# A change to a kernel

A Trainium2 kernel in raw Bass. Each change is traced through the code before it is run; then its result is given, and at the end why.

## The inputs

From the reference program:

~~~python
D_MODEL = 1024
BATCH = 1
SEQ = 128
DEPTH = 4
DEC_BATCH = 1
DEC_SEQ = 128
PAST_LEN = 128
GRID_W = 64
N_MIXERS = 3
N_DN = (DEPTH + 2) // 3
N_SC = (DEPTH + 1) // 3
N_NA = DEPTH // 3
N_DENSE = (DEPTH + 1) // 2
N_MOE = DEPTH // 2
DN_DK = 128
DN_DV = 128
DN_HEADS = D_MODEL // DN_DK
DN_CONV = 3
DN_CHUNK = 64
SC_CONV = 3
NA_HD = 64
NA_HEADS = D_MODEL // NA_HD
WIN_H = 8
WIN_W = 16
NA_QB = WIN_W
NA_KB = 2 * WIN_W
D_FF = 2816
N_EXPERTS = 8
TOP_K = 2
D_FF_EXPERT = 1408
EPS = 1e-6
NEG_INF = -1e30
kernel_name = "hybrid_diffusion_trunk_step"
~~~

The reference program's inputs, by name, type and shape:

~~~text
x_prompt: float32 [1, 128, 1024]
x_sample: float32 [1, 128, 1024]
state_dn: float32 [1, 2, 2, 8, 128, 128]
cache_na_k: float32 [1, 1, 16, 128, 64]
cache_na_v: float32 [1, 1, 16, 128, 64]
c: float32 [1, 1024]
c_ctx: float32 [1024]
ada_w: float32 [4, 1024, 6144]
ada_b: float32 [4, 6144]
norm_mix: float32 [4, 1024]
norm_ffn: float32 [4, 1024]
dn_w_in: float32 [2, 1024, 4096]
dn_w_ab: float32 [2, 1024, 32]
dn_conv: float32 [2, 3, 3072]
dn_a_log: float32 [2, 2, 8]
dn_dt_bias: float32 [2, 2, 8]
dn_norm: float32 [2, 128]
dn_w_out: float32 [2, 1024, 1024]
sc_w_in: float32 [1, 1024, 3072]
sc_conv: float32 [1, 3, 1024]
sc_w_out: float32 [1, 1024, 1024]
na_w_qkv: float32 [1, 1024, 3072]
na_q_norm: float32 [1, 64]
na_k_norm: float32 [1, 64]
na_rpb: float32 [1, 16, 15, 31]
na_w_out: float32 [1, 1024, 1024]
ff_w_gu: float32 [2, 1024, 5632]
ff_w_down: float32 [2, 2816, 1024]
moe_router: float32 [2, 1024, 8]
moe_w_gu: float32 [2, 8, 1024, 2816]
moe_w_down: float32 [2, 8, 1408, 1024]
~~~

## The kernel

This version passes the check below. Parts that the changes do not touch are left out, as marked.

~~~python
from contextlib import ExitStack
import numpy as np
import concourse.bass as bass
from concourse import mybir
ALU = mybir.AluOpType
ACT = mybir.ActivationFunctionType
AX = mybir.AxisListType
F32 = mybir.dt.float32
P = 128
DM = 1024
KC = DM // P
T = 128
# ... lines 13 to 17 left out
DFF, DFE, NE, TOP_K = 2816, 1408, 8, 2
# ... lines 19 to 22 left out
SLOTS = 11
SLOT = 3072
SCR = {"dn": 5, "na": 3}
LEV = 6
HB = 64
CAP, SMALL_CAP, BLK, PW = 96, 64, 32, 352
PIECES_OF, SPARE = 4, KC * PW
PAIR = CAP + SMALL_CAP
STEPS, QUARTER = 3, 256
EXTRA = 5
NARROW = NE - 1
ROUND_CAP = [CAP, SMALL_CAP, CAP, SMALL_CAP, CAP, SMALL_CAP, CAP] + [P] * (1 + EXTRA + 1)
COLS = NE + EXTRA + 1
RND = NE + EXTRA
assert len(ROUND_CAP) == COLS
CAND = 3 * NE
KIND = ["dn", "sc", "na", "dn"]
# ... lines 40 to 44 left out
def shape_constants():
# ... lines 46 to 49 left out
    c[:, C_RCAP:C_RCAP + COLS] = ROUND_CAP[:NARROW] + [0] * (COLS - NARROW)
# ... lines 51 to 70 left out
N_IN = {"dn": 16, "sc": 12, "na": 12}
# ... lines 72 to 95 left out
class Plan:
    def __init__(self):
        self.first, self.slot, self.before, self.arrived = [], [], [], []
        self.scratch, self.scratch_before, self.moe_slot, self.moe_before = {}, {}, {}, {}
        self.ada = {}
        holder, landed, ptr, held, k = [None] * SLOTS, [0] * SLOTS, 0, [], 0
        def add(n, dmas):
            nonlocal ptr
            for _ in range(n):
# ... lines 105 to 110 left out
                holder[ptr] = ("unit", len(self.slot) - 1)
                ptr = (ptr + 1) % SLOTS
        for l in range(DEPTH):
# ... lines 114 to 133 left out
            else:
                self.moe_slot[l] = [(ptr + j) % SLOTS for j in range(SLOTS)]
                self.moe_before[l] = [holder[x] for x in self.moe_slot[l]]
                for j, x in enumerate(self.moe_slot[l]):
                    holder[x] = ("moe", j)
            self.first.append(f)
PLAN = Plan()
DN_LAYERS = [l for l in range(DEPTH) if KIND[l] == "dn"]
def trunk(nc, a, outs):
    y_p, y_s, new_dn, new_k, new_v = outs
    with ExitStack() as ctx:
# ... lines 145 to 148 left out
        ring = sb("ring", [P, SLOTS, SLOT])
# ... lines 150 to 164 left out
        y_rows = nc.dram_tensor("y_rows", (RND * P, DM), F32, kind="Internal").ap()
        rpad = nc.dram_tensor("rpb_rows", (NH * 3, GRID_W * 127), F32, kind="Internal").ap()
# ... lines 167 to 183 left out
        def scratch(l, off, *dims):
            s0, n = PLAN.scratch[l], SCR[KIND[l]]
            v = ring[:, s0:s0 + n, :].rearrange("p s n -> p (s n)")[:, off:off + int(np.prod(dims))]
            assert off + int(np.prod(dims)) <= n * SLOT
# ... lines 188 to 194 left out
        xtok = wk(0, 2, DM)
# ... lines 196 to 199 left out
        h_tok = wk(0, 2, DM)
# ... lines 201 to 203 left out
        y_e, y_w, y_m = wk(6464, STEPS, QUARTER), wk(6464, DM), wk(6464, 512)
        y_lo, y_hi = wk(7552, 2, DM), hT[:].rearrange("p a b -> p (a b)").rearrange("p (g n) -> p g n", g=2)
# ... lines 206 to 218 left out
        order_e = wk(9880, COLS).bitcast(mybir.dt.int32)
        rounds = wk(9894, 1).bitcast(mybir.dt.int32)
# ... lines 221 to 231 left out
        na_vtok = wk(W4, 2, DM)
# ... lines 233 to 237 left out
                                                    sem("rpb_rows"), sem("bias_in"))
        state_out = [sem("state_out0"), sem("state_out1")]
        kv_out, y_out = sem("kv_out"), sem("y_out")
        unit_done = sem("unit_done")
        p_pro, p_ss, p_gu, p_ab, p_at = (sem("p_" + n) for n in ("pro", "ss", "gu", "ab", "at"))
        d_ae, d_ar = sem("d_ae"), sem("d_ar")
        piece_in = [sem(f"piece_in{b}") for b in range(BUFS)]
        d_pan, p_as = sem("d_pan"), sem("p_as")
        p_l2, p_vt, p_kt, p_ct, p_fin = (sem("p_" + n) for n in ("l2", "vt", "kt", "ct", "fin"))
        p_gc, p_kk, p_ks, p_w, p_ut, p_y, p_z, p_tz, p_o = (
            sem("p_" + n) for n in ("gc", "kk", "ks", "w", "ut", "y", "z", "tz", "o"))
        p_last = sem("p_last")
        p_s, p_pt, p_av = sem("p_s"), sem("p_pt"), sem("p_av")
        d_chain, d_pro, d_x, d_h, d_prod, d_act, d_mix, d_conv, d_l2, d_vt, d_kt, d_ct = (
            sem("d_" + n) for n in ("chain", "pro", "x", "h", "prod", "act", "mix", "conv", "l2",
                                    "vt", "kt", "ct"))
        d_z = sem("d_z")
        d_bias = sem("d_bias")
        d_gate, d_fin, d_nx = sem("d_gate"), sem("d_fin"), sem("d_nx")
        d_dec, d_qd, d_m, d_r0, d_v, d_t, d_q = (sem("d_" + n) for n in ("dec", "qd", "m", "r0", "v", "t", "q"))
        d_max, d_p, d_pt = (sem("d_" + n) for n in ("max", "p", "pt"))
        a_chain, a_pro, a_sq, a_rs, a_h, a_pj, a_sl, a_silu, a_l2sq, a_l2n, a_l2r, a_gate = (
            sem("a_" + n) for n in ("chain", "pro", "sq", "rs", "h", "pj", "sl", "silu", "l2sq", "l2n", "l2r", "gate"))
        a_dec, a_qe, a_ut, a_y, a_z, a_o = (sem("a_" + n) for n in ("dec", "qe", "ut", "y", "z", "o"))
        a_exp, a_pt, a_mix = (sem("a_" + n) for n in ("exp", "pt", "mix"))
        o_z, filled = sem("o_z"), sem("filled")
        moe_in = [sem(f"moe_in{x}") for x in range(SLOTS + 1)]
        moe = {n: sem(f"m_{n}") for n in
             ("p_gu", "p_tr", "p_dn", "p_ga", "p_ht", "p_rt", "p_yt", "p_td",
              "a_silu", "a_at", "a_y", "a_xg", "a_ht", "a_lg", "a_lo",
              "d_act", "d_y", "d_g", "d_xg", "d_ht", "d_sel", "d_np", "d_lg", "d_idx", "d_yt", "y_out", "o_but",
              "p_bt", "p_sc", "a_bt", "d_bk", "d_yr", "d_res",
              "lo_in", "hi_in0", "hi_in1")}
        ctx.enter_context(nc.allow_non_contiguous_dma("weight panels and small parameters"))
        PAIRS = H // 2
        NA_ACC = 7
        NA_PANELS = [1, 3, 2, 2, 0, 3, 3, 2, 0, 0]
        NA_WARM = [0, 0, 0, 0, 0, 0, 0, 0, 0, 5]
        NA_DONE, NA_TURN = (3, 7), (4, 8)
        assert sum(NA_PANELS) == NA_CORE
        PJ0 = {0: 0, 1: 12, 2: 20, 3: 32}
        SL0 = {0: 0, 3: 12}
        L20 = {0: 0, 2: 12, 3: 20}
        VT0, KT0 = {0: 0, 2: 4, 3: 8}, {0: 0, 2: 2, 3: 4}
        MIX0 = {0: 0, 1: 4, 3: 8}
        SMALL = {0: 48, 1: 64, 3: 112}
        FFN0 = {0: 0, 2: 22}
        FB = [0, 1, 7]
        GATE, UP, DOWN, SPARES = [0, 1, 2, 3], [4, 5, 6, 7], [8, 9, 10], SLOTS
        DN_ORDER = [0, 1, 6, 7, 2, 3, 4, 5, 8, 9, 10]
        DN_SLOT = [DN_ORDER[0:3], DN_ORDER[3:6], DN_ORDER[6:9]]
        LANDED = {j: 16 for j in GATE + UP} | {8: 32, 9: 32, 10: 32, SPARES: 48}
# ... lines 290 to 295 stand in the diff
            return 2 * per * (hd // 2) + 2 * k + hd % 2 + 1
        def head(l, j, p):
            h = 2 * j + p
            return h, 2 * (j % 2) + p, H * DN_LAYERS.index(l) + h, 3 * p + 2 * (j % 2), 6 + p
        def ps4(b):
            return ps[:, b, :].rearrange("p (c n) -> p c n", c=4)
        def sv(i, *dims):
            n = int(np.prod(dims))
            v = sm[:, i, 0:n]
            if len(dims) == 1:
                return v
            names = "abcd"[:len(dims)]
            return v.rearrange("p (%s) -> p %s" % (" ".join(names), " ".join(names)),
                               **dict(zip(names, dims)))
        DTB, EXPA, U_, BCP, MAX0, AU, EX, LN1, EB, G_, B1, BETA, GC, TG, EG, KD, NEG_EG, BKD = range(18)
        LG, CMB, MX4, GQ, SEL, MX = range(18, 24)
        def AT(l, p): return scratch(l, 2560 * p, 4, P)
        def QD(l, p): return scratch(l, 2560 * p + 512, 4, P)
        def TT(l, p): return scratch(l, 2560 * p + 1024, 4, P)
        def UT(l, p): return scratch(l, 2560 * p + 1536, 2, 4, HB)
        def UTF(l, p): return scratch(l, 2560 * p + 1536, 8 * HB)
        ROWS_OF = [slice(0, HB), slice(HB, P)]
        def crossed_d(h):
            return 1 - (h // 2) % 2
        def crossing(p):
            return 3 * p + 1
        def t_at(h, c):
            return c % 2 + (0 if c // 2 == crossed_d(h) else 2)
        def MM(l, p): return scratch(l, 2560 * p + 2048, 4, P)
        def MW(l, p): return scratch(l, 2560 * p + 2048, 4, HB)
        def S0(l): return scratch(l, 10240, 2, H, P)
        def STG(l, p): return scratch(l, 12288 + 256 * p, 2, P)
        def QE(l, p): return scratch(l, 12800 + 256 * p, 2, P)
        def R0(l, p): return scratch(l, 13824 + 256 * p, 2, P)
        def VS(l, p): return scratch(l, 14848 + 256 * p, 2, P)
        def ROWS512(l, core=False):
            if KIND[l] == "na" and not core:
                return scratch(l, 4096, 512)
            return hT[:, 4:6, :].rearrange("p k n -> p (k n)") if core else scratch(l, 4608, 512)
        def CB(l, b): return scratch(l, 520 * b, 2, 2, 130)
        def CY(l, b): return scratch(l, 1040 + 512 * b, 2, NT)
        def SQ(l, b): return scratch(l, (7168 if KIND[l] == "na" else 2560) + 512 * b, 512)
        def RS(l, b): return scratch(l, (8192 if KIND[l] == "na" else 3584) + 512 * b, 512)
        def SS(p): return scratch(2, 4096 + 768 * p, 2, 384)
        def PT(p): return scratch(2, 5632 + 768 * p, 2, 384)
        kctok, vctx, kctxT = scratch(2, 0, NH * HD), scratch(2, 1024, NH, HD), scratch(2, 2048, KC, P)
        ktok_na = scratch(2, 3072, NH * HD)
        def pair(t, w):
            return t[:, 2 * w:2 * w + 2, :].rearrange("p c n -> p (c n)")
        block = ctx.enter_context(nc.Block())
        @block.sync
        def _(sp):
            sp.dma_start(cst[:, 0:C_TF], a["consts"][:, 0:C_TF]).then_inc(consts_in, 16)
            sp.dma_start(xtok[:, 0, :], a["x_prompt"][0]).then_inc(x_in, 16)
            sp.dma_start(xtok[:, 1, :], a["x_sample"][0]).then_inc(x_in, 16)
            done = [0]
# ... lines 352 to 355 left out
            def free(kind, m):
                if kind == "moe":
                    sp.wait_ge(moe["p_dn"], done[0] * 4 + (m - 11 if m in DOWN else 0))
                elif kind == "unit":
                    sp.wait_ge(unit_done, m + 1)
                elif m == 1:
                    sp.wait_ge(a_mix, KC)
                    sp.wait_ge(kv_out, 32)
                else:
                    sp.wait_ge(d_mix, 4 if m == 0 else 12)
                    for out in state_out:
                        sp.wait_ge(out, 64 if m == 0 else 128)
            def panel(n, w, n0, width):
                slot_free(n)
                dst = ring[:, PLAN.slot[n], 0:KC * width].rearrange("p (k n) -> p k n", k=KC)
                sp.dma_start(dst, w[:, n0:n0 + width].rearrange("(k p) n -> p k n", p=P)) \
                    .then_inc(slot_in[PLAN.slot[n]], 16)
            def rows(i):
                n, k = PLAN.ada[i], i % ADA_K
                l, t = ORDER[i // ADA_K] // ADA_T, ORDER[i // ADA_K] % ADA_T
                slot_free(n)
                sp.dma_start(ring[:, PLAN.slot[n], 0:2048],
                             a["ada_w"][l, k * P:(k + 1) * P, 2048 * t:2048 * (t + 1)]) \
                    .then_inc(slot_in[PLAN.slot[n]], 16)
            def ffn_unit(s, landed, gate, up, down):
                g = ring[:, s, 0:KC * P].rearrange("p (k n) -> p k n", k=KC)
                v = ring[:, s, KC * P:2 * KC * P].rearrange("p (k n) -> p k n", k=KC)
                sp.dma_start(g, gate).then_inc(landed, 16)
                sp.dma_start(v, up).then_inc(landed, 16)
                sp.dma_start(ring[:, s, 2 * KC * P:SLOT], down).then_inc(landed, 16)
            for l in range(DEPTH):
                f = PLAN.first[l]
                w_in, w_out = {"dn": (a["dn_w_in"][l // 3], a["dn_w_out"][l // 3]),
                               "sc": (a["sc_w_in"][0], a["sc_w_out"][0]),
                               "na": (a["na_w_qkv"][0], a["na_w_out"][0])}[KIND[l]]
                for name, i in sequence(l):
                    if (l, name, i) == (0, "in", 0):
                        sp.dma_start(cst[:, C_TF:NCONST], a["consts"][:, C_TF:NCONST]).then_inc(consts_in, 16)
                    if name == "ada":
                        rows(i)
                    elif name == "in":
                        c = 4 * (i % 3) + i // 3 if KIND[l] == "sc" else i
                        panel(f["in"][i], w_in, 256 * c, 256)
                    else:
                        panel(f["out"][i], w_out, 256 * i, 256)
                n0 = f["ffn"]
                def dense(it, j):
                    gu, dn = a["ff_w_gu"][l // 2], a["ff_w_down"][l // 2]
                    c = it * DFE + j * P
                    ffn_unit(PLAN.slot[n0 + j], slot_in[PLAN.slot[n0 + j]],
                             gu[:, bass.ds(c, P)].rearrange("(k p) n -> p k n", p=P),
# ... lines 407 to 440 stand in the diff
                        dense(0, j)
                    with sp.Fori(1, DFF // DFE) as it:
                        for j in range(SLOTS):
                            sp.wait_ge(unit_done, it * SLOTS + (n0 + j - SLOTS + 1))
                            dense(it, j)
                else:
# ... lines 447 to 464 stand in the diff
            sp.dma_start(y_p[0], xtok[:, 0, :]).then_inc(y_out, 16)
            sp.wait_ge(d_fin, 4)
            sp.dma_start(y_s[0], xtok[:, 1, :]).then_inc(y_out, 16)
            sp.wait_ge(y_out, 32)
        @block.gpsimd
        def _(po):
            def rows(k, r0, src):
                po.dma_start(prow[r0:r0 + src.shape[0], k, 0:src.shape[1]], src).then_inc(par_in, 16)
            for l in range(DEPTH):
                rows(l, 0, a["ada_b"][l].rearrange("(n p) -> n p", p=P))
                rows(l, 48, a["norm_mix"][l].rearrange("(n p) -> n p", p=P))
                rows(l, 56, a["norm_ffn"][l].rearrange("(n p) -> n p", p=P))
            for l in DN_LAYERS:
                for j in range(3):
                    rows(4 + l, 24 * j, a["dn_conv"][l // 3, j].rearrange("(n p) -> n p", p=P))
                rows(4 + l, 72, a["dn_norm"][l // 3:l // 3 + 1])
            for j in range(3):
                rows(5, 8 * j, a["sc_conv"][0, j].rearrange("(n p) -> n p", p=P))
            for half in range(2):
                for r, nm in enumerate(("na_q_norm", "na_k_norm")):
                    po.dma_start(prow[r:r + 1, 6, half * HD:(half + 1) * HD], a[nm]).then_inc(par_in, 16)
            def dn_small(j):
                po.dma_start(wab[:], a["dn_w_ab"][j].rearrange("(k p) n -> p k n", p=P)).then_inc(small_in, 16)
                po.dma_start(arow[0:1, 0:16], a["dn_a_log"][j:j + 1].rearrange("o d h -> o (d h)")) \
                    .then_inc(small_in, 16)
                po.dma_start(arow[0:1, 16:32], a["dn_dt_bias"][j:j + 1].rearrange("o d h -> o (d h)")) \
                    .then_inc(small_in, 16)
            def dn_states(l):
                i, j = DN_LAYERS.index(l), l // 3
                if isinstance(PLAN.scratch_before[l], int):
                    po.wait_ge(unit_done, PLAN.scratch_before[l] + 1)
                for d in range(2):
                    po.dma_start(S0(l)[:, d], a["state_dn"][0, j, d].rearrange("h k v -> k h v")) \
                        .then_inc(s0_in, 16)
                for h in range(H):
                    po.wait_ge(a_o, H * i + h + 1)
                    po.dma_start(new_dn[0, j, :, h].rearrange("d k v -> k d v"), STG(l, h % 2)) \
                        .then_inc(state_out[h % 2], 16)
            def ffn_panels(l):
                base = PIECE0[l]
                po.wait_ge(d_h, 8 * (2 * l + 2))
                po.wait_ge(a_h, 8 * (2 * l + 2))
                for n in range(PIECES[l]):
                    x, k, h = n // (2 * ADA_K), n // 2 % ADA_K, n % 2
                    third, b = ORDER[FFN_ADA[l][x]], (base + n) % BUFS
                    c = 2048 * (third % ADA_T) + 1024 * h
                    if n >= BUFS:
                        po.wait_ge(d_pan, 2 * (base + n - BUFS + 1))
                    po.dma_start(piece[b], a["ada_w"][third // ADA_T, k * P:(k + 1) * P, c:c + 1024]) \
                        .then_inc(piece_in[b], 16)
            dn_small(0)
            po.memset(tick[0:1, :], 0.0).then_inc(moe["y_out"], 64)
            done = [0]
            def experts(l):
                i = l // 2
                def fetch(dst, x, landed):
                    for g in range(2):
# ... lines 522 to 527 stand in the diff
                po.wait_ge(moe["o_but"], i + 1)
# ... lines 529 to 534 stand in the diff
            for h in range(NH):
                po.dma_start(rpb_sb[3 * h:3 * h + 3, 48:79], a["na_rpb"][0, h, WIN_H - 2:WIN_H + 1, :]) \
                    .then_inc(rpb_in, 16)
            po.wait_ge(rpb_in, 16 * NH)
            po.dma_start(rpad.rearrange("r (c u) -> r c u", u=127),
                         rpb_sb[0:48, None, :].to_broadcast([48, GRID_W, 127])).then_inc(rpb_rows, 16)
            dn_states(0)
            for x in range(RND):
                r0 = ROUND_CAP[x] if x < NARROW else 0
                po.dma_start(y_rows[P * x + r0:P * (x + 1), :], a["x_prompt"][0, r0:P]).then_inc(filled, 16)
            po.dma_start(rout[:], a["moe_router"][0].rearrange("(k p) n -> p k n", p=P)).then_inc(small_in, 16)
            ffn_panels(0)
            experts(1)
            assert PLAN.scratch_before[2] == "moe"
            po.wait_ge(d_x, 16)
            po.wait_ge(rpb_rows, 16)
            for r in range(2):
                for r2 in range(2):
                    src = bass.AP(rpad.tensor, (r2 - r + 1) * GRID_W * 127 + 63,
                                  [[126, GRID_W], [3 * GRID_W * 127, NH], [1, GRID_W]])
                    po.dma_start(na_bias[r * GRID_W:(r + 1) * GRID_W, :, r2 * GRID_W:(r2 + 1) * GRID_W],
                                 src).then_inc(bias_in, 16)
            po.dma_start(kctok.rearrange("p (h d) -> p h d", h=NH),
                         a["cache_na_k"][0, 0].rearrange("h l d -> l h d")).then_inc(ctx_in, 16)
            po.dma_start(vctx, a["cache_na_v"][0, 0].rearrange("h l d -> l h d")).then_inc(ctx_in, 16)
            po.wait_ge(d_vt, VT0[2] + 4)
            po.dma_start(new_v[0, 0].rearrange("h t d -> t h d"),
                         na_vtok[:, 0, :].rearrange("p (h d) -> p h d", h=NH)).then_inc(kv_out, 16)
            po.wait_ge(d_kt, KT0[2] + 2)
            po.dma_start(new_k[0, 0].rearrange("h t d -> t h d"),
                         ktok_na.rearrange("p (h d) -> p h d", h=NH)).then_inc(kv_out, 16)
            po.wait_ge(kv_out, 32)
            dn_small(1)
            ffn_panels(2)
            dn_states(3)
            po.dma_start(rout[:], a["moe_router"][1].rearrange("(k p) n -> p k n", p=P)).then_inc(small_in, 16)
            experts(3)
            for out in state_out:
                po.wait_ge(out, 8 * H * len(DN_LAYERS))
        @block.tensor
        def _(pe):
            def mm(out, lhsT, rhs, start=True, stop=True, **kw):
                return pe.matmul(out, lhsT, rhs, start=start, stop=stop, **kw)
            def arrive(n):
                pe.wait_ge(slot_in[PLAN.slot[n]], PLAN.arrived[n])
            pe.wait_ge(consts_in, 16)
            pe.wait_ge(x_in, 32)
            for b in range(4):
                for k in range(2):
                    for g in range(2):
                        c = 2 * b + k
                        ins = pe.transpose(ps[:, 2 + b, (2 * k + g) * P:(2 * k + g + 1) * P],
# ... lines 587 to 598 left out
            def ada(acc, tr=None, buf=None):
# ... lines 600 to 604 left out
                elif k == 0 and ada_turned[0] < i // ADA_K:
                    ada_turn(tr, buf)
                arrive(n)
                for q in range(4):
                    ins = mm(ps[32 * q:32 * q + 2, acc, :], csil[:, :, k],
                             ring[:, PLAN.slot[n], 512 * q:512 * q + 512], k == 0, k == ADA_K - 1)
                ins.then_inc(unit_done, 1)
# ... lines 612 to 620 left out
            def project(n, b, rhs, s=None, between=None):
                arrive(n)
                w = ring[:, PLAN.slot[n], 0:KC * 256].rearrange("p (k n) -> p k n", k=KC)
# ... lines 624 to 632 left out
                ins.then_inc(unit_done, 1)
            def out_proj(l):
                def mixed(k):
                    if KIND[l] == "na":
                        pe.wait_ge(a_mix, k + 1)
                    elif k % 2 == 0:
                        pe.wait_ge(d_mix, MIX0[l] + k // 2 + 1)
# ... lines 640 to 642 left out
                w = ring[:, PLAN.slot[n], 0:KC * 256].rearrange("p (k n) -> p k n", k=KC)
# ... lines 644 to 650 left out
                ins.then_inc(unit_done, 1)
# ... lines 652 to 660 left out
            def deltanet(l):
# ... lines 662 to 696 left out
                for w in range(16):
                    if 2 <= w < 14:
                        pe.wait_ge(a_pj, PJ0[l] + w - 1)
                    elif w >= 14:
# ... lines 701 to 707 left out
                    elif w == 12:
# ... lines 709 to 711 left out
                    elif w == 13:
# ... lines 713 to 715 left out
                    elif w == 14:
# ... lines 717 to 761 left out
                def blocks():
                    for c in range(4):
                        for b in range(2):
                            yield c, slice(HB * b, HB * b + HB)
# ... lines 766 to 794 left out
                def s_w(lev):
                    def f(h, w, hd, X, Y):
# ... lines 797 to 800 left out
                        for (c, r, x), (c2, r2) in zip(crossed(h), straight(h)):
                            at = HB * (c % 2)
                            mm(ps[x, crossing(h % 2), at:at + HB], AT(l, w)[r, c, r], t_of(h, w, c, r))
                            ins = mm(ps[r2, X, at:at + HB], AT(l, w)[r2, c2, r2], t_of(h, w, c2, r2))
# ... lines 805 to 835 left out
                lo, hi = slice(0, HB), slice(HB, P)
# ... lines 837 to 906 left out
            def attention(l):
# ... lines 908 to 931 left out
                for w in range(12):
# ... lines 933 to 937 left out
                    elif w == 9:
                        v_turned(0)
                    elif w == 10:
# ... lines 941 to 943 left out
                    elif w == 11:
# ... lines 945 to 951 left out
                def scores(j):
                    if j >= 2:
                        pe.wait_ge(a_exp, j - 1)
                    for hh in range(2):
                        r, b = slice(64 * hh, 64 * hh + 64), 2 * (j % 2) + hh
# ... lines 957 to 971 left out
                def values(j):
# ... lines 973 to 977 left out
                    for hh in range(2):
                        r, h = slice(64 * hh, 64 * hh + 64), 2 * j + hh
                        c = slice(h * HD, (h + 1) * HD)
# ... lines 981 to 1003 left out
            done = [0]
            def experts(l):
                s, i, q0 = 2 * l + 1, l // 2, done[0]
# ... lines 1007 to 1033 left out
                def landed(q, j):
                    pe.wait_ge(moe_in[j], q * LANDED[j] + LANDED[j])
                def piece_of(j):
                    return ring[:, PLAN.moe_slot[l][j], 0:SPARE].rearrange("p (k n) -> p k n", k=KC)
                def down_rows(c):
                    j = [x for x in range(3) if c in DN_SLOT[x]][0]
                    at = DN_SLOT[j].index(c) * DM
                    return ring[:, PLAN.moe_slot[l][DOWN[j]], at:at + DM]
                def quarter(c, g):
                    if c in DN_ORDER[9:]:
                        return ring[:, PLAN.moe_slot[l][4 * (c - DN_ORDER[9]) + g], SPARE:SLOT]
                    return down_rows(c)[:, QUARTER * g:QUARTER * (g + 1)]
                def down_landed(q, n):
                    for j, first in ((8, 0), (9, 3), (10, 6), (SPARES, 9)):
                        if n == first:
                            landed(q, j)
                def down_done(ins, n):
                    if n in (2, 5, 8, 10):
                        ins.then_inc(moe["p_dn"], 1)
                def columns(q, slots, s, bank, x_of):
# ... lines 1054 to 1061 left out
                    ins.then_inc(moe["p_gu"], 2 if s == 2 else 1)
# ... lines 1063 to 1070 left out
                def down(q, n0, n1, turned, first):
                    pe.wait_ge(moe["a_at"], q * 4 + turned)
                    if n0 == 0 and not first:
                        pe.wait_ge(moe["a_y"], q)
                        pe.wait_ge(moe["d_y"], q)
                    for n in range(n0, n1):
                        down_landed(q, n)
                        for b in range(STEPS):
                            lhsT = ma_T[:, P * n + BLK * b:P * n + BLK * (b + 1)]
                            for g in range(4):
                                ins = mm(ps[BLK * g:BLK * (g + 1), 4 + b // 2, QUARTER * (b % 2):QUARTER * (b % 2 + 1)],
                                         lhsT, quarter(DN_ORDER[n], g), n == 0 and b % 2 == 0, n == 10,
                                         skip_group_check=True)
                        down_done(ins, n)
                def columns_small(q, slots, bank):
# ... lines 1086 to 1093 left out
                    ins.then_inc(moe["p_gu"], 2)
# ... lines 1095 to 1105 left out
                def down_small(q, s):
# ... lines 1107 to 1110 left out
                    for n in (range(4, 11) if s else range(4)):
                        c = DN_ORDER[n]
                        down_landed(q, n)
                        at = c * P if c < 6 else (c - 6) * P + HB
                        for h in ((0, 1) if n >= 9 else (None,)):
                            for b in range(2):
                                for x in range(2):
                                    t = 2 * x + b
                                    w = down_rows(c)[:, 512 * x:512 * x + 512] if h is None else quarter(c, 2 * x + h)
                                    y = slice(0, 512) if h is None else slice(QUARTER * h, QUARTER * (h + 1))
                                    ins = mm(ps[BLK * t:BLK * (t + 1), 4 + x, y], ma_T[:, at + BLK * b:at + BLK * (b + 1)],
# ... lines 1122 to 1134 left out
                def whole(q, j, bank, gi=None):
# ... lines 1136 to 1143 left out
                    ins.then_inc(moe["p_gu"], 1)
# ... lines 1145 to 1183 left out
                def down_wide(q, n0, n1, turned):
# ... lines 1185 to 1188 left out
                    def part(n, x):
# ... lines 1190 to 1193 left out
                        for h in range(2):
                            ins = mm(ps[:, 4 + x, QUARTER * h:QUARTER * (h + 1)], lhsT, quarter(c, 2 * x + h), False, n == 10,
# ... lines 1196 to 1202 left out
                    if n1 == 11:
                        down_landed(q, 9)
                        for x in range(2):
                            part(9, x)
                            part(10, x).then_inc(moe["p_td" if x == 0 else "p_dn"], 1)
# ... lines 1208 to 1233 left out
                def body(q, upcoming, first=False):
# ... lines 1235 to 1245 left out
                    down(q, 0, 2, 1, first)
                    turn(q, 2, (2, 3, 4, 5), 4)
                    down(q, 2, 4, 2, first)
# ... lines 1249 to 1252 left out
                    down(q, 4, 8, 3, first)
# ... lines 1254 to 1256 left out
                    down(q, 8, 11, 4, first)
# ... lines 1258 to 1266 left out
                for p in range(NARROW // 2):
                    small(q0 + (2 * p + 1), n0 + (p + 1))
                    body(q0 + (2 * p + 2), n0 + (p + 2) if p < NARROW // 2 - 1 else None)
                pe.wait_ge(moe["d_np"], i + 1)
                n_last = pe.value_load(rounds[0:1, 0:1], min_val=1, max_val=1 + EXTRA)
                with pe.Fori(0, n_last) as r:
                    wide(q0 + NARROW + r)
                done[0] = pe.snap(q0 + n_last + NARROW)
            def ffn(l):
                n0, c0 = PLAN.first[l]["ffn"], FFN0[l]
                revs = DFF // DFE
                def gate_up(it, j, first, between=None):
# ... lines 1279 to 1282 left out
                    w = ring[:, PLAN.slot[n], 0:2 * KC * P].rearrange("p (v k n) -> p v k n", v=2, k=KC)
# ... lines 1284 to 1292 left out
                    ins.then_inc(p_gu, 1)
                def down(it, j, start=False, stop=False):
                    pe.wait_ge(d_act, it * SLOTS + (c0 + j + 1))
                    w = ring[:, PLAN.slot[n0 + j], 2 * KC * P:SLOT]
                    for k in range(KC):
                        ins = mm(ps[:, 2 + k // 2, (k % 2) * NT:(k % 2 + 1) * NT], w[:, k * P:(k + 1) * P],
                                 act_s[:, j % 3, :], start and k % 2 == 0, stop, skip_group_check=True)
                        if stop and k in (1, 3, 5):
                            ins.then_inc(p_last, 1)
                    return ins.then_inc(unit_done, 1)
# ... lines 1303 to 1310 left out
                for n in range(SLOTS * revs):
# ... lines 1312 to 1314 left out
                    if n > 0:
                        down((n - 1) // SLOTS, (n - 1) % SLOTS, start=n == 1)
                down(revs - 1, SLOTS - 1, stop=True)
            for l in range(DEPTH):
# ... lines 1319 to 1329 left out
                {"dn": deltanet, "sc": shortconv, "na": attention}[KIND[l]](l)
# ... lines 1331 to 1340 left out
        def _(act):
# ... lines 1342 to 1352 left out
            def norm(s):
                act.preload_act_table_set("natural_log_exp_and_others")
                for b in range(4):
                    if s % 4 == 0 and s > 0:
                        act.wait_ge(moe["d_res"], done[0] * 4 + (b + 1 - 7 * s))
                    elif s > 0:
# ... lines 1359 to 1363 left out
                link(f(rstd[:], ps[:, 7, 0:NT], ACT.Ln, scale=1.0 / DM, bias=eps[:, 0:1]))
# ... lines 1365 to 1389 left out
            def deltanet(l):
# ... lines 1391 to 1394 left out
                for w in range(13):
                    if w < 12:
                        act.wait_ge(unit_done, u[w] + 1)
# ... lines 1398 to 1448 left out
                def s_o(h, w, hd, X, Y):
                    act.wait_ge(p_o, hd + 1)
                    if hd >= 2:
                        act.wait_ge(state_out[h % 2], 16 * (hd // 2))
# ... lines 1453 to 1472 left out
            def shortconv(l):
                u = PLAN.first[l]["in"]
                for j in range(4):
                    if j >= 2:
                        act.wait_ge(d_mix, MIX0[l] + j - 1)
                    for part, t in ((0, sc_b), (1, sc_c)):
                        act.wait_ge(unit_done, u[3 * j + part] + 1)
                        f(t[:, j % 2].rearrange("p c n -> p (c n)"), ps[:, (3 * j + part) % 2, :],
                          ACT.Copy).then_inc(a_pj, 1)
            def attention(l):
                u = PLAN.first[l]["in"]
                dest = [pair(t, w) for t in (qT, kT, mixT) for w in range(4)]
                for w in range(12):
                    act.wait_ge(unit_done, u[w] + 1)
# ... lines 1487 to 1525 left out
            done = [0]
            def experts(l):
                i, q0 = l // 2, done[0]
# ... lines 1529 to 1539 left out
                def gated(q, bank, col, step, n=1):
                    act.wait_ge(moe["p_gu"], q * 8 + step)
                    f(ma[:, col:col + PW], ps[:, bank, 0:PW], ACT.Silu).then_inc(moe["a_silu"], n)
                def gated_small(q, s):
                    act.wait_ge(moe["p_gu"], q * 8 + (2 + 2 * s))
                    for rows, at in zip(ROWS_OF, (HB, 0)):
                        ins = f(ma[rows, at + PW * s:at + PW * (s + 1)], ps[rows, s, 0:PW], ACT.Silu)
                    ins.then_inc(moe["a_silu"], 2)
                def turned(q, n, at, count, cols=P, done=1):
                    act.wait_ge(moe["p_tr"], q * 4 + (n + done))
                    if n == 0:
                        act.wait_ge(moe["p_dn"], q * 4)
                    f(ma_T[:, at * P:(at + count) * P].rearrange("p (c n) -> p c n", c=count)[:, :, 0:cols],
                      ps4(6)[:, 0:count, 0:cols], ACT.Copy).then_inc(moe["a_at"], done)
                def output(q, m):
                    act.wait_ge(moe["p_dn"], q * 4 + 4)
                    act.wait_ge(moe["y_out"], m * 64 + 64)
                    f(y_w[:, 0:512], ps[:, 4, :], ACT.Copy).then_inc(moe["a_y"], 1)
                def store(q, r):
                    act.wait_ge(moe["a_y"], q + 1)
                    act.wait_ge(moe["d_y"], q + 1)
                    for x in range(4):
                        act.dma_start(y_rows[bass.ds(r * P, CAP), QUARTER * x:QUARTER * (x + 1)]
                                      .rearrange("(b t) n -> t b n", b=STEPS), y_e[BLK * x:BLK * (x + 1)]) \
                            .then_inc(moe["y_out"], 16)
                def output_small(q, m):
                    act.wait_ge(moe["p_dn"], q * 4 + 4)
                    act.wait_ge(moe["y_out"], m * 64 + 64)
                    f(y_m[0:64, :], ps[0:64, 4, :], ACT.Copy).then_inc(moe["a_y"], 1)
                def store_small(q, r):
                    act.wait_ge(moe["a_y"], q + 1)
                    act.wait_ge(moe["d_y"], q + 1)
                    for x in range(4):
                        act.dma_start(y_rows[bass.ds(r * P, 64), QUARTER * x:QUARTER * (x + 1)],
                                      y_m[64 * (x // 2):64 * (x // 2) + 64, QUARTER * (x % 2):QUARTER * (x % 2 + 1)]) \
                            .then_inc(moe["y_out"], 16)
                def small(r):
                    q = q0 + r
                    output(q - 1, r + (NARROW * i - 1))
# ... lines 1579 to 1582 left out
                    turned(q, 0, 0, 2, done=2)
                    act.wait_ge(moe["p_tr"], q * 4 + 4)
                    f(ma_T[:, 2 * P:5 * P + HB], ps[:, 6, 0:3 * P + HB], ACT.Copy).then_inc(moe["a_at"], 2)
                def body(r, upcoming, first=False):
                    q = q0 + r
                    if not first:
                        output_small(q - 1, r + (NARROW * i - 1))
# ... lines 1590 to 1602 left out
                def wide(r):
# ... lines 1604 to 1621 left out
                    act.wait_ge(moe["y_out"], (i + 1) * NARROW * 64 + 64)
# ... lines 1623 to 1626 left out
                with act.Fori(0, NARROW // 2 - 1) as p:
                    small(p * 2 + 1)
                    body(p * 2 + 2, p + (n0 + 2))
                small(NARROW - 2)
                body(NARROW - 1, None)
                output(q0 + (NARROW - 1), NARROW * (i + 1) - 1)
                store(q0 + (NARROW - 1), NARROW - 1)
                act.wait_ge(moe["d_np"], i + 1)
                n_last = act.value_load(rounds[0:1, 0:1], min_val=1, max_val=1 + EXTRA)
                with act.Fori(0, n_last) as r:
                    wide(r + NARROW)
                done[0] = act.snap(q0 + n_last + NARROW)
            def ffn(l):
                c0 = FFN0[l]
                def unit(it, j, first):
                    act.wait_ge(p_gu, it * SLOTS + (c0 + j + 1))
# ... lines 1643 to 1645 left out
                for n in range(SLOTS * (DFF // DFE)):
                    unit(n // SLOTS, n % SLOTS, n < SLOTS)
            for l in range(DEPTH):
                norm(2 * l)
                {"dn": deltanet, "sc": shortconv, "na": attention}[KIND[l]](l)
# ... lines 1651 to 1653 left out
        def _(dve):
# ... lines 1655 to 1676 left out
            def ada_rows(acc, buf):
                t = ada_out[0]
                ada_out[0] += 1
                dve.wait_ge(unit_done, PLAN.ada[ADA_K * (t + 1) - 1] + 1)
# ... lines 1681 to 1716 left out
            def out_proj(l):
                for i in range(4):
                    dve.wait_ge(unit_done, PLAN.first[l]["out"][i] + 1)
# ... lines 1720 to 1733 left out
            def deltanet(l):
# ... lines 1735 to 1744 left out
                if isinstance(PLAN.scratch_before[l], int):
                    dve.wait_ge(unit_done, PLAN.scratch_before[l] + 1)
# ... lines 1747 to 1768 left out
                def z_out(m):
                    dve.wait_ge(unit_done, PLAN.first[l]["in"][12 + m] + 1)
# ... lines 1771 to 1815 left out
                def s_dec(*ds):
                    def f(h, w, hd, X, Y):
                        dve.wait_ge(p_gc, hd + 1)
                        for d in ds:
# ... lines 1820 to 1822 left out
                        if ds[-1] == 1:
# ... lines 1824 to 1880 left out
                for j in range(PAIRS + 1):
# ... lines 1882 to 1889 left out
                    for lev in range(1, LEV if j < PAIRS else 1):
# ... lines 1891 to 1894 left out
                        elif j + 1 < PAIRS:
                            s_dec((lev - 1) % 2)(*head(l, j + 1, (lev - 1) // 2))
                for m in range(4):
# ... lines 1898 to 1902 left out
                    tt(t, t, pair(zT, m), ALU.mult).then_inc(d_mix, 1)
            def shortconv(l):
# ... lines 1905 to 1909 left out
                for j in range(4):
                    b = j % 2
                    dve.wait_ge(a_pj, PJ0[l] + 2 * j + 2)
                    dve.wait_ge(unit_done, u[3 * j + 2] + 1)
# ... lines 1914 to 1920 left out
                    tt(mixT[:, 2 * j:2 * j + 2, :], sc_y[:, b], sc_b[:, b], ALU.mult).then_inc(d_mix, 1)
# ... lines 1922 to 1979 left out
            done = [0]
# ... lines 1981 to 2019 left out
            def overflow(l):
# ... lines 2021 to 2023 left out
                link(tt(before_e[:, 0, :, 1:NE], taken[:, 0:NE, None].to_broadcast([P, NE, NARROW]),
                        taken[:, None, 1:NE].to_broadcast([P, NE, NARROW]), ALU.is_gt))
# ... lines 2026 to 2063 left out
                cp(order_e[:, 0:RND], experts_f[:, 0:RND])
                ts(rounds, mx[:, 1:2], 1.0, None, ALU.add).then_inc(moe["d_np"], 1)
# ... lines 2066 to 2091 left out
            def experts(l):
                i, q0 = l // 2, done[0]
                routing(l)
                def col(t, g, q):
                    return t[:, g, q:q + 1] if isinstance(q, int) else t[:, g, bass.ds(q, 1)]
# ... lines 2097 to 2111 left out
                def output(q, m):
                    dve.wait_ge(moe["p_dn"], q * 4 + 4)
                    dve.wait_ge(moe["y_out"], m * 64 + 64)
                    cp(y_e[:, 2, :], ps[:, 5, 0:QUARTER]).then_inc(moe["d_y"], 1)
                def output_wide(q):
                    dve.wait_ge(moe["p_dn"], q * 4 + 4)
                    dve.wait_ge(moe["y_out"], (i + 1) * NARROW * 64 + 64)
                    cp(y_w[:, 512:1024], ps[:, 5, :]).then_inc(moe["d_y"], 1)
                def gated(q, rows, bank, col, step, silu, out=None):
                    dve.wait_ge(moe["a_silu"], q * 4 + silu)
                    dve.wait_ge(moe["p_gu"], q * 8 + step)
                    t = ma[rows, col:col + PW]
                    return tt(t if out is None else out, t, ps[rows, bank, 0:PW], ALU.mult)
                def wide(r):
                    q = q0 + r
                    w, gi = q - (7 * i + 7), q - 3 * (i + 1)
                    whole = slice(0, P)
# ... lines 2129 to 2152 left out
                def output_small(q, m):
                    dve.wait_ge(moe["p_dn"], q * 4 + 4)
                    dve.wait_ge(moe["y_out"], m * 64 + 64)
                    cp(y_m[64:P, :], ps[64:P, 5, :]).then_inc(moe["d_y"], 1)
                def small(r):
                    q = q0 + r
                    output(q - 1, r + (NARROW * i - 1))
                    for s in range(2):
                        for rows, at in zip(ROWS_OF, (HB, 0)):
                            ins = gated(q, rows, 2 + s, at + PW * s, 6 + 2 * s, 2 + 2 * s)
                        ins.then_inc(moe["d_act"], 2)
                def body(r, upcoming, first=False):
                    q = q0 + r
                    if not first:
                        output_small(q - 1, r + (NARROW * i - 1))
                    for s, bank, step, silu in ((0, 3, 5, 1), (1, 0, 6, 2), (2, 1, 8, 4)):
                        gated(q, slice(0, CAP), bank, GATE_COL[s], step, silu)
                        gated(q, slice(CAP, P), bank, GATE_COL[s], step, silu,
                              ma[BLK * s:BLK * (s + 1), GATE_COL[3]:GATE_COL[3] + PW]) \
                            .then_inc(moe["d_act"], 2 if s == 2 else 1)
                        if s == 1:
                            if upcoming is not None:
                                chosen_pair(upcoming, r + 1)
                            else:
                                chosen(n0 + 4, NARROW)
# ... lines 2178 to 2187 left out
                with dve.Fori(0, NARROW // 2 - 1) as p:
                    small(p * 2 + 1)
                    body(p * 2 + 2, p + (n0 + 2))
                small(NARROW - 2)
                body(NARROW - 1, None)
                output(q0 + (NARROW - 1), NARROW * (i + 1) - 1)
                n_last = dve.value_load(rounds[0:1, 0:1], min_val=1, max_val=1 + EXTRA)
                with dve.Fori(0, n_last) as r:
                    wide(r + NARROW)
                done[0] = dve.snap(q0 + n_last + NARROW)
                dve.wait_ge(moe["d_res"], done[0] * 4 + (4 - 28 * (i + 1)))
                dve.memset(col_v[0:1, 0, 0:1], 0.0).then_inc(d_x, 4)
            def ffn(l):
                c0, revs = FFN0[l], DFF // DFE
                def unit(it, j, first):
                    dve.wait_ge(a_silu, it * SLOTS + (c0 + j + 1))
                    if not first or j >= 3:
                        dve.wait_ge(unit_done, it * SLOTS + (PLAN.first[l]["ffn"] + j - last_in(j) + 1))
# ... lines 2206 to 2223 left out
                for n in range(SLOTS * revs):
                    unit(n // SLOTS, n % SLOTS, n < SLOTS)
# ... lines 2226 to 2234 left out
                for b in range(4):
                    if b < 3:
                        dve.wait_ge(p_last, 3 * (l // 2) + b + 1)
                    else:
                        dve.wait_ge(unit_done, PLAN.first[l]["ffn"] + SLOTS * revs)
                    residual(l, b, 2 + b, 40)
            for l in range(DEPTH):
# ... lines 2242 to 2246 left out
                {"dn": deltanet, "sc": shortconv, "na": attention}[KIND[l]](l)
# ... lines 2248 to 2253 left out
_INS = ["x_prompt", "x_sample", "state_dn", "cache_na_k", "cache_na_v", "c", "c_ctx", "ada_w", "ada_b",
        "norm_mix", "norm_ffn", "dn_w_in", "dn_w_ab", "dn_conv", "dn_a_log", "dn_dt_bias", "dn_norm",
        "dn_w_out", "sc_w_in", "sc_conv", "sc_w_out", "na_w_qkv", "na_q_norm", "na_k_norm", "na_rpb",
        "na_w_out", "ff_w_gu", "ff_w_down", "moe_router", "moe_w_gu", "moe_w_down"]
_OUTS = [(1, T, DM), (1, T, DM), (1, 2, 2, H, P, P), (1, 1, NH, T, HD), (1, 1, NH, T, HD)]
def kernel(**inputs):
# ... lines 2260 to 2263 left out
    for name in _INS + ["consts"]:
        x = shape_constants() if name == "consts" else np.ascontiguousarray(inputs[name])
        arrays[f"in_{name}"] = x
        args[name] = nc.dram_tensor(f"in_{name}", x.shape, mybir.dt.from_np(x.dtype), kind="ExternalInput").ap()
    outs = [nc.dram_tensor(f"out_{i}", shape, F32, kind="ExternalOutput").ap() for i, shape in enumerate(_OUTS)]
# ... lines 2269 to 2271 left out
~~~

## The check

Each version is built for the chip and then run in the instruction-level simulator with its race detector on. The run must end, and the outputs must be finite and agree with the reference within bounds. A version can fail by a data race, a semaphore race, a deadlock, NaN or inf, wrong values, a read of memory that it has not written, or a refusal by the build. The simulator fills memory that was never written with NaN and refuses most reads of bytes that still belong to an earlier tile.

## Change 1, to the kernel above

~~~diff
--- before.py
+++ after.py
@@ -290,6 +290,27 @@
         HALF = 2 * PW
         GATE_COL = [0, HALF, PW, HALF + PW]
         ROWS = [64, 64, 64, 64, 73, 24, 2, 73]
+        def expert_down(eng, l, e, j):
+            dn, at = a["moe_w_down"][l // 2], PLAN.moe_slot[l]
+            def down(c, n, x):
+                eng.dma_start(ring[:, at[j], x * DM:(x + n) * DM].rearrange("p (c n) -> p c n", c=n),
+                              dn[e, c * P:(c + n) * P, :].rearrange("e (c p) n -> p (e c) n", p=P)) \
+                    .then_inc(moe_in[j], 16)
+            if j == 8:
+                down(0, 2, 0)
+                down(6, 1, 2)
+            elif j == 9:
+                down(7, 1, 0)
+                down(2, 2, 1)
+            elif j == 10:
+                down(4, 2, 0)
+                down(8, 1, 2)
+            else:
+                for c, g, n in ((0, 0, 3), (0, 3, 1), (1, 0, 4)):
+                    row, s = (9 + c) * P, at[4 * c + g]
+                    eng.dma_start(ring[:, s:s + n, SPARE:SLOT],
+                                  dn[e, row:row + P, QUARTER * g:QUARTER * (g + n)]
+                                  .rearrange("e p (g n) -> p (e g) n", n=QUARTER)).then_inc(moe_in[j], 16)
         def last_in(j):
             return 3 if j >= 3 else {0: 2, 1: 2, 2: 5}[j]
         def nth(hd, k, per):
@@ -407,34 +428,15 @@
                              gu[:, bass.ds(c + DFF, P)].rearrange("(k p) n -> p k n", p=P),
                              dn[bass.ds(c, P), :])
                 def expert(e, j):
-                    gu, dn = a["moe_w_gu"][l // 2], a["moe_w_down"][l // 2]
+                    gu = a["moe_w_gu"][l // 2]
                     e, at = bass.ds(e, 1), PLAN.moe_slot[l]
                     def columns(c):
                         sp.dma_start(ring[:, at[j], 0:SPARE].rearrange("p (k n) -> p k n", k=KC),
                                      gu[e, :, c:c + PW].rearrange("e (k p) n -> p (e k) n", p=P)).then_inc(moe_in[j], 16)
-                    def down(c, n, x):
-                        sp.dma_start(ring[:, at[j], x * DM:(x + n) * DM].rearrange("p (c n) -> p c n", c=n),
-                                     dn[e, c * P:(c + n) * P, :].rearrange("e (c p) n -> p (e c) n", p=P)) \
-                            .then_inc(moe_in[j], 16)
                     if j in GATE:
                         columns(GATE_COL[j])
                     elif j in UP:
                         columns(DFE + GATE_COL[j - 4])
-                    elif j == 8:
-                        down(0, 2, 0)
-                        down(6, 1, 2)
-                    elif j == 9:
-                        down(7, 1, 0)
-                        down(2, 2, 1)
-                    elif j == 10:
-                        down(4, 2, 0)
-                        down(8, 1, 2)
-                    else:
-                        for c, g, n in ((0, 0, 3), (0, 3, 1), (1, 0, 4)):
-                            row, s = (9 + c) * P, at[4 * c + g]
-                            sp.dma_start(ring[:, s:s + n, SPARE:SLOT],
-                                         dn[e, row:row + P, QUARTER * g:QUARTER * (g + n)]
-                                         .rearrange("e p (g n) -> p (e g) n", n=QUARTER)).then_inc(moe_in[j], 16)
                 if l % 2 == 0:
                     for j in range(SLOTS):
                         slot_free(n0 + j)
@@ -447,18 +449,15 @@
                     for j in range(SLOTS):
                         if PLAN.moe_before[l][j]:
                             free(*PLAN.moe_before[l][j])
-                        expert(0, j)
-                    expert(0, SPARES)
+                        if j not in DOWN:
+                            expert(0, j)
                     sp.wait_ge(moe["d_np"], l // 2 + 1)
                     n_last = sp.value_load(rounds[0:1, 0:1], min_val=1, max_val=1 + EXTRA)
                     n_more = sp.snap(n_last + (NARROW - 1))
                     with sp.Fori(0, n_more) as r:
                         e = sp.value_load(order_e[0:1, bass.ds(r + 1, 1)], min_val=0, max_val=NE - 1)
-                        for j in (0, 1, 3, 2, 4, 5, 7, 6, 8, 9, 10, SPARES):
-                            if j in DOWN + [SPARES]:
-                                sp.wait_ge(moe["p_dn"], (done[0] + r) * 4 + (j - 7))
-                            else:
-                                sp.wait_ge(moe["p_gu"], (done[0] + r) * 8 + (j + 1))
+                        for j in (0, 1, 3, 2, 4, 5, 7, 6):
+                            sp.wait_ge(moe["p_gu"], (done[0] + r) * 8 + (j + 1))
                             expert(e, j)
                     done[0] = sp.snap(done[0] + n_more + 1)
             sp.wait_ge(d_fin, 2)
@@ -522,6 +521,22 @@
                         po.indirect_dma_start(dst[:, g, :], None, y_rows,
                                               bass.IndirectOffsetOnAxis(ap=rows_at[:, g, x:x + 1], axis=0)) \
                             .then_inc(landed[g], 16)
+                po.wait_ge(unit_done, max(m for kind, m in PLAN.moe_before[l] if kind == "unit") + 1)
+                if l == 3:
+                    po.wait_ge(d_mix, 12)
+                    for out in state_out:
+                        po.wait_ge(out, 128)
+                for j in DOWN + [SPARES]:
+                    expert_down(po, l, slice(0, 1), j)
+                po.wait_ge(moe["d_np"], i + 1)
+                n_last = po.value_load(rounds[0:1, 0:1], min_val=1, max_val=1 + EXTRA)
+                def next_down(r):
+                    e = po.value_load(order_e[0:1, bass.ds(r + 1, 1)], min_val=0, max_val=NE - 1)
+                    for j in DOWN + [SPARES]:
+                        po.wait_ge(moe["p_dn"], (done[0] + r) * 4 + (j - 7))
+                        expert_down(po, l, bass.ds(e, 1), j)
+                with po.Fori(0, NARROW) as r:
+                    next_down(r)
                 po.wait_ge(moe["y_out"], (i + 1) * NARROW * 64 + 64)
                 po.tensor_tensor(tick[0:1, :], iota[0:1, 0:1], iota[0:1, 0:1], ALU.mult).then_inc(moe["o_but"], 1)
                 po.wait_ge(moe["d_idx"], i + 1)
@@ -529,6 +544,9 @@
                 po.wait_ge(filled, 16 * RND)
                 fetch(y_lo, 1, [moe["lo_in"]] * 2)
                 fetch(y_hi, 0, [moe["hi_in0"], moe["hi_in1"]])
+                with po.Fori(NARROW, NARROW - 1 + n_last) as r:
+                    next_down(r)
+                done[0] = po.snap(done[0] + n_last + NARROW)
             po.wait_ge(unit_done, PLAN.first[0]["in"][0] + 1)
             po.memset(rpb_sb[0:48, :], 0.0).then_inc(o_z, 1)
             po.wait_ge(o_z, 1)
~~~

### Trace

1. Hunks, in order.
- `expert_down(eng, l, e, j)`: the three down slots and the spare columns, ring slots `at[j]` and `[SPARE:SLOT]`, semaphores `moe_in[8..11]`.
- SP `expert`: loses its down branches.
- SP MoE loop: first fill skips `DOWN` and `SPARES`; loop keeps eight gate/up slots and their `p_gu` waits, loses the `p_dn` waits.
- Pool `experts`: waits on `unit_done`, `d_mix`, `state_out`, `d_np`; first down fill; `Fori(0, NARROW)` of `next_down`.
- Pool, after the fetches: `Fori(NARROW, NARROW - 1 + n_last)`, then `done[0]`.

2. Does the moved helper write the same bytes? j=8: chunks 0,1 at 0..2047 and chunk 6 at 2048..3071. `DN_SLOT[0]` is `[0, 1, 6]`, matching. j=9: chunk 7 at 0, chunks 2,3 at 1024; `[7, 2, 3]`. j=10: 4,5,8. Spares: chunks 9 and 10 into columns 2816..3071 of `at[0..3]` and `at[4..7]`. DMA counts are 2,2,2,3, hence 32,32,32,48, equal to `LANDED`. The names `a`, `ring`, `moe_in`, `QUARTER` are all in the enclosing scope. The first fill takes `slice(0, 1)`, expert 0, as `expert(0, j)` did. The copies have equal dtypes and no PSUM operand, so the Pool queue may carry them.

3. How many rounds does each side fill? PE runs q = 0..6, then `Fori(0, n_last)`: 7 + n_last rounds. SP: 1 + (n_last + 6). Pool: 1, then r=0..6 filling rounds 1..7, then r=7..n_last+5, which is n_last-1 trips. The sum is n_last + 7. `done[0] = po.snap(done[0] + n_last + NARROW)` advances by the same number, and `next_down` reads `done[0]` before that. `order_e` index: r+1 runs 1..7, then up to 7 + 5 - 1 + 1 = 12 at n_last = 6; `COLS` is 14 and `cp(order_e[:, 0:RND], ...)` writes columns 0..12. No unwritten index.

4. Can the second loop have no trip? At n_last=1 the bounds are 7 and 7. The other loops over `n_last` have at least one trip. If such a loop ran its body once regardless, p_dn 29..32 would still arrive, but an extra fill would upset the counts for layer 3. The Trainium skill does not say how the loop tests its bound; a range over [7, 7) is read as empty, and nothing printed contradicts that. A residue of doubt remains. The expression form is no obstacle: `6 + n_last` is an int plus a loaded value, as `q0 + n_last + NARROW` is with q0 = 0.

5. Are refills ordered behind PE's reads? `next_down` waits `(done[0] + r) * 4 + (j - 7)`. For r=0: 1, 2, 3, 4; `down_done` increments after n = 2, 5, 8, 10, the last uses of slots 8, 9, 10 and the spares. Middle r=3: 13..16, round 3's increments. r=6: 25..28. These are increments attached to matmuls, which complete in issue order, so they cover the earlier reads. The refill for round r+1 raises `moe_in[j]` only after PE consumed round r's count, so `landed(q, j)` cannot be met by a later fill. The skill's DMA page warns about two in-flight DMAs on one semaphore; here the wait asks for the full sum of one fill, and no second fill is in flight.

6. Does the first fill wait for the old holders of all slots? SP calls `free` per slot; Pool takes `max(m ...)` over units. `unit_done` is one cumulative count that SP already compares with m+1, so the maximum covers every unit holder, including the gate slots whose spare columns are written. For l=1, is there a scratch holder? Dense layer 0 takes 22 units, two passes over all slots, after the layer's scratch, so layer 1 meets only units, and no empty entry that would break the unpacking. For l=3, layer 2's dense units likewise cover all, then layer 3's scratch of five slots may remain. `free` in its last branch asks d_mix 12 and both state_out 128; Pool waits the same three values. The d_mix count is MIX0[3] + 4 = 12; each state_out gets four DMAs of 16 per layer, 64, then 128. The Pool queue has issued all of them in `dn_states(3)` before `experts(3)`. Reachable.

7. Does SP lose an order it needed? Its loop now runs r ahead only under `p_gu >= (done + r) * 8 + (j + 1)`, the same wait per slot as before. The removed `p_dn` waits protected only bytes SP no longer writes. Leaving the layer, `free("moe", m)` still waits `p_dn` at done*4 - 3, -2, -1 for the down slots and done*4 for the rest; PE reached those only after `moe_in` said Pool's writes landed. So layer 2's panels are ordered after Pool's writes through PE.

8. Registers' memory: who writes `order_e` and `rounds`? The DVE in `overflow`, with `d_np` on the later write; Pool waits `d_np >= i + 1` before loading. Layer 3 rewrites them: Pool's last load in layer 1 precedes a DMA that PE awaits, and PE's results precede `d_res` that DVE waits for. Closed. `n_last` itself is read before the round-1 fill, so it is covered too.

9. Can Pool's new blocking starve anyone? Trace layer 1. PE round 0 needs Pool's first fill, which waits only units of earlier work; Pool arrives there after `ffn_panels(0)`, as before. `d_np` comes from routing, while DVE's down-side waits need only round 0 landed, already issued. First loop: round r+1's fill needs only round r's p_dn, r ≤ 6. None of rounds 0..6 waits on `lo_in` or `o_but` in the printed lines, and earlier code sent the fetches only after `y_out` at 7*64+64 = 512, when all seven narrow stores had landed, so narrow rounds cannot have needed them. Round 7's fill is issued at r=6, before that `y_out` wait, so the first wide round has its weights. Then tick, `d_idx`, `filled`, the fetches; then round 8's fill waits p_dn 29..32 from round 7. If wide round 7 needs a fetch, it is already on the queue. No cycle appears.

10. Is the fetch into `y_hi`, which aliases `hT`, affected? It now follows p_dn 28 as well as its old waits, so it is only later. In layer 3 with `done[0]` = 7 + n1, the first wait is (7+n1)*4 + 1, above layer 1's total of (7+n1)*4, so old increments cannot meet it. Pool's following work (bias, caches, `dn_small(1)`) waits, besides its old waits, for the last refill, which needs the penultimate wide round; PE gets there without it.

11. The wide bodies' and `down_small`'s lines are left out, but their p_dn counts are unchanged, four per round as the old SP waits required. Riskiest access: Pool's refill of the down slots against PE's reads, closed by `po.wait_ge(moe["p_dn"], (done[0] + r) * 4 + (j - 7))`. The remaining doubt is the possibly empty second loop. Forecast: the version should pass.

Verdict before the run: it passes the check (chance of passing: 80 in 100).

### Result

The version failed with a data race.

~~~text
RaceCondition: Single-core race (core 0)
WRITE(ring) without proper synchronization with prior op WRITE(ring) that updates moe_in8 to 272, but this WRITE only waited on moe_in8 >= 256. Both are SDMA packets (numbered per (queue, engine) ring, over the whole run, in the order their producers registered them): prior is packets on SWDGE queue 0 (qPoolDynamic) engines 0,1,2,3,4,5,6,7,8,9,10,11,12,13,14,15 (#211 on engine 0); current is packets on HWDGE queue of SP (qSPDynamicHW) engines 0,1,2,3,4,5,6,7,8,9,10,11,12,13,14,15 (#199 on engine 0): different DMA queues, and nothing but a waited semaphore orders packets across queues. Remedy:  [cut]
Prior Instruction I-1104 :  PL DMACopy out=[dt.float32@ring_set+27648:[[33792, 128], [1024, 2], [1, 1024]], R64[Pool_bcreg0_lo:Pool_bcreg0_hi]] in=[dt.float32@in_moe_w_down_set:R[Pool_tmp_1102][[1024, 128], [131072, 2], [1, 1024]], R64[Pool_bcreg0_lo:Pool_bcreg0_hi]] queue=qPoolDynamic mode=Copy oob_is_err=True cce_op=AluOpType.bypass single_packet=False ant_dge_precooked=False  update:S[moe_in8]+=16
Current Instruction I-411 :  SP DMACopy wait:S[m_p_dn]>=R[SP_tmp_408] out=[dt.float32@ring_set+27648:[[33792, 128], [256, 8], [1, 256]]] in=[dt.float32@in_na_w_qkv_set+1280:[[3072, 128], [393216, 8], [1, 256]]] queue=qSPDynamicHW mode=Copy oob_is_err=True cce_op=AluOpType.bypass single_packet=False ant_dge_precooked=True  update:S[slot_in9]+=16
~~~

## Trying a fix

Step 4 raised this case but took the loop as empty. The current write is SP's layer 2 panel into slot 9; its `m_p_dn` wait covers `moe_in8` only to 256, eight fills of 32. The prior write, Pool's `down(0, 2, 0)`, raises it to 272: half of a ninth. So `n_last` is 1: the first fill plus seven trips already make eight, and `Fori(NARROW, NARROW - 1 + n_last)`, from 7 to 7, evidently ran once. Its `p_dn` waits, 29 to 32, are met by round 7, and PE never consumes the extra fill. The message's remedy is cut. Another wait in SP would leave that surplus count, so the repair must keep every loop nonempty: six trips before the fetches, `n_last` after. The other printed loops have at least one trip.

~~~diff
--- before.py
+++ after.py
@@ -536,5 +536,5 @@
                         po.wait_ge(moe["p_dn"], (done[0] + r) * 4 + (j - 7))
                         expert_down(po, l, bass.ds(e, 1), j)
-                with po.Fori(0, NARROW) as r:
+                with po.Fori(0, NARROW - 1) as r:
                     next_down(r)
                 po.wait_ge(moe["y_out"], (i + 1) * NARROW * 64 + 64)
@@ -545,5 +545,5 @@
                 fetch(y_lo, 1, [moe["lo_in"]] * 2)
                 fetch(y_hi, 0, [moe["hi_in0"], moe["hi_in1"]])
-                with po.Fori(NARROW, NARROW - 1 + n_last) as r:
+                with po.Fori(NARROW - 1, NARROW - 1 + n_last) as r:
                     next_down(r)
                 done[0] = po.snap(done[0] + n_last + NARROW)
~~~

Fills now number 1 + 6 + `n_last`, PE's count, so the last one is consumed before SP reuses slot 9. Round 7's fill moves behind the fetches. Their `y_out` wait needs only narrow rounds 0 to 6, whose weights are issued earlier; `d_idx`, counted once per layer, likely precedes the wide loop. No cycle follows from the printed lines. The left-out wide bodies and layer 3, which the stopped run may not have reached, remain the risk. Chance of passing: 84 in 100.

The patched version passed the check.

The run bears out the trip count and shows no fault behind it. The patch cures the fault; the patched version was not run on a chip. The two bounds were tested only together. Keeping every loop nonempty is one repair, not the only one: skipping the second loop when `n_last` is 1 was not tried. Round 7's down fill gives up its place ahead of the `y_out` wait and the fetches. "PE never consumes the extra fill" holds for layer 1 only: in layer 3 that fill would meet PE's first `moe_in8` wait. That `d_idx` comes in time was guessed from left-out lines.

## Why change 1 failed

A `Fori` here evidently runs its body before it tests its bound: the failing count shows a trip with both bounds at 7. Before the change SP made all refills in one loop of `n_last + (NARROW - 1)` trips, at least seven. By the DMA page only a waited semaphore orders DMAs across queues, so a chip running the extra trip could leave expert rows in layer 2's panel (not run).

The trace in hindsight. Step 4 asked the right question and leaned the wrong way: "a range over [7, 7) is read as empty, and nothing printed contradicts that". That nothing contradicted this reading was taken as support, though steps 4 and 11 kept the doubt open. The printed code gave a warning: every other loop over `n_last` has at least one trip, with `min_val=1`. The new bounds alone reach zero trips.

Following the body once would have shown the race: Pool's threshold of 29 is also SP's, 8*4 + (8-11), so neither write waits for the other. Step 4 looked only at layer 3's counts. That second damage would follow too: the complete ninth fill raises `moe_in8` to 288, which is PE's first wait there, 8*32 + 32. The patched version makes no such fill.

Step 3's sum `n_last + 7` gives 8 when `n_last` is 1, but the failing version makes 9 fills. Step 5's "the full sum of one fill" does not protect PE in layer 3, where the extra fill alone meets PE's wait. Step 7's order "through PE" and step 8's "precedes a DMA that PE awaits" fail for a fill that PE does not await in layer 1. Step 10's last refill, said to need "the penultimate wide round", here waits for round 7, the last one. Step 11 took the riskiest access to be Pool's refill against PE's reads; it was Pool's refill against SP's next panel, which the quoted wait does not order.

To carry over. When a change splits a loop with a run-time bound, put the smallest loaded value into each part. A `Fori` part that can have no trip must be taken to run once, and its waits and writes followed through.
